# A change to a kernel

A Trainium2 kernel in Tile for eight cores. Each change is traced through the code before it is run; then its result is given, and at the end why.

## The inputs

From the reference program:

~~~python
D_MODEL = 1024
BATCH = 1
SEQ = 1024
DEPTH = 2
CHUNK = 64
Q_BLOCK = 128
D_MIX = D_MODEL
HEAD_DIM = 64
D_FOX = D_MIX // 2
FOX_HEADS = D_FOX // HEAD_DIM
D_S5 = D_MIX // 4
S5_GROUP_CH = 16
S5_GROUPS = D_S5 // S5_GROUP_CH
S5_STATE = 64
D_RET = D_MIX // 4
RET_HEADS = D_RET // HEAD_DIM
ROPE_BASE = 10000.0
EPS = 1e-6
SPLIT_SIZES = (D_FOX, D_FOX, D_FOX, FOX_HEADS, D_S5, D_RET, D_RET, D_RET, D_MIX)
D_IN_PROJ = 3 * D_FOX + FOX_HEADS + D_S5 + 3 * D_RET + D_MIX
kernel_name = 'hybrid_fox_s5_retention_block'
_drawn_inputs = setup_float32
def setup_float32(seed: int = 0) -> dict:
    key = jax.random.key(0)
    ks = jax.random.split(key, 17)
    f32 = jnp.float32
    x = jax.random.normal(ks[0], (BATCH, SEQ, D_MODEL), f32)
    norm_w = 1.0 + 0.02 * jax.random.normal(ks[1], (DEPTH, D_MODEL), f32)
    w_in = jax.random.normal(ks[2], (DEPTH, D_MODEL, D_IN_PROJ), f32) * D_MODEL ** -0.5
    fox_b_f = 3.0 + 0.5 * jax.random.normal(ks[3], (DEPTH, FOX_HEADS), f32)
    s5_a_re = -0.5 + 0.01 * jax.random.normal(ks[4], (DEPTH, S5_GROUPS, S5_STATE), f32)
    s5_a_im = (math.pi * jnp.arange(S5_STATE, dtype=f32)[None, None, :]
               + 0.01 * jax.random.normal(ks[5], (DEPTH, S5_GROUPS, S5_STATE), f32))
    s5_b_re = jax.random.normal(ks[6], (DEPTH, S5_GROUPS, S5_STATE, S5_GROUP_CH), f32) * (2 * S5_GROUP_CH) ** -0.5
    s5_b_im = jax.random.normal(ks[7], (DEPTH, S5_GROUPS, S5_STATE, S5_GROUP_CH), f32) * (2 * S5_GROUP_CH) ** -0.5
    s5_c_re = jax.random.normal(ks[8], (DEPTH, S5_GROUPS, S5_GROUP_CH, S5_STATE), f32) * S5_STATE ** -0.5
    s5_c_im = jax.random.normal(ks[9], (DEPTH, S5_GROUPS, S5_GROUP_CH, S5_STATE), f32) * S5_STATE ** -0.5
    s5_d = jax.random.normal(ks[10], (DEPTH, D_S5), f32)
    s5_log_dt = jax.random.uniform(ks[11], (DEPTH, S5_GROUPS), f32, math.log(1e-3), math.log(1e-1))
    s5_w_glu = jax.random.normal(ks[12], (DEPTH, D_S5, D_S5), f32) * D_S5 ** -0.5
    ret_gn_w = 1.0 + 0.02 * jax.random.normal(ks[13], (DEPTH, D_RET), f32)
    w_out = jax.random.normal(ks[14], (DEPTH, D_MIX, D_MODEL), f32) * (0.5 * D_MIX ** -0.5)
    final_norm_w = 1.0 + 0.02 * jax.random.normal(ks[15], (D_MODEL,), f32)
    return {'x': x, 'norm_w': norm_w, 'w_in': w_in, 'fox_b_f': fox_b_f,
            's5_a_re': s5_a_re, 's5_a_im': s5_a_im, 's5_b_re': s5_b_re, 's5_b_im': s5_b_im,
            's5_c_re': s5_c_re, 's5_c_im': s5_c_im, 's5_d': s5_d, 's5_log_dt': s5_log_dt,
            's5_w_glu': s5_w_glu, 'ret_gn_w': ret_gn_w, 'w_out': w_out, 'final_norm_w': final_norm_w}
def setup_float32(seed=0):
    import zlib
    import numpy as np
    out = dict(_drawn_inputs(seed))
    spreads = {}
    factors = {'norm_w': 5.652,
     's5_a_re': 64.0,
     's5_a_im': 64.0,
     's5_b_re': 64.0,
     's5_b_im': 64.0,
     's5_c_re': 64.0,
     's5_c_im': 64.0,
     's5_log_dt': 64.0,
     'ret_gn_w': 8.0,
     'final_norm_w': 8.195}
    for name, (base, spread) in spreads.items():
        noise = np.random.default_rng([zlib.crc32(name.encode()), seed]).standard_normal(out[name].shape)
        drawn = base * np.exp(spread * noise) if base else spread * noise
        out[name] = __import__('jax').numpy.asarray(drawn.astype(out[name].dtype))
    for name, factor in factors.items():
        out[name] = (out[name] * factor).astype(out[name].dtype)
    return out
def setup_inputs():
    return {k: jnp.asarray(v).astype(jnp.bfloat16) for k, v in setup_float32(0).items()}
~~~

## The kernel

This version passes the check below. Parts that the changes do not touch are left out, as marked.

~~~python
import math
import ml_dtypes
import numpy as np
import concourse.bass as bass
from concourse import mybir
AF = mybir.ActivationFunctionType
OP = mybir.AluOpType
AX = mybir.AxisListType.X
BF = mybir.dt.bfloat16
HF = mybir.dt.float16
F32 = mybir.dt.float32
ALL = ("core_a", "core_b", "hbm")
# ... lines 13 to 15 left out
def input_shard_spec():
    return {
# ... lines 18 to 23 left out
        "s5_d": (None, ALL),
        "s5_log_dt": (None, ALL),
    }
def _consts():
    bf, hf = ml_dtypes.bfloat16, np.float16
    c = {}
    eye = np.eye(128, dtype=np.float32)
# ... lines 31 to 37 stand in the diff
        d = m % 64
        perm[(m - d) + (d + 32) % 64, m] = 1.0
    isel = np.zeros((128, 8, 16), np.float32)
    for t in range(128):
        isel[t, t % 8, t // 8] = 1.0
    c["packh"] = np.concatenate([perm, isel.reshape(128, 128)], 1).astype(hf)
# ... lines 44 to 63 left out
def kernel(tc, ins, outs):
# ... lines 65 to 72 left out
    dma = nc.sync.dma_start
    dma2 = nc.scalar.dma_start
    cd = {k: nc.inline_tensor(val, name="cst_" + k) for k, val in _consts().items()}
    def after(inst, dep):
        tc.add_manual_dep(inst.ins, dep.ins.name,
                          mybir.DependencyInfo(mybir.DependencyClass.Sync, mybir.DependencyReason.DATA),
                          reason="keep the DMA queue free")
    with tc.sbuf_pool(name="sb", bufs=1) as sb, tc.sbuf_pool(name="wk", bufs=1) as wk, \
            tc.sbuf_pool(name="w2", bufs=2) as w2, \
            tc.psum_pool(name="psb", bufs=2) as psb, tc.psum_pool(name="pss", bufs=4) as pss:
        def big(name):
            return psb.tile([128, 1024], F32, name=name, tag="big")
        def sm(name, shape=(128, 512), dt=F32):
            return pss.tile(list(shape), dt, name=name, tag="sm")
        def T(name, shape, dt, tag=None):
            return wk.tile(list(shape), dt, name=name, tag=tag or name)
        xo = sb.tile([128, 1024], BF, name="xo")
        dma(out=xo[:], in_=x_in[0, bass.ds(pid * 128, 128), :])
        slow = dict(allow_slow_non_contiguous=True)
        identh = sb.tile([128, 128], HF, name="identh")
        are = sb.tile([128, 2], BF, name="are")
        aim = sb.tile([128, 2], BF, name="aim")
        ldt = sb.tile([128, 2], BF, name="ldt")
        nw = sb.tile([128, 2, 8], BF, name="nw")
        dma2(out=identh[:], in_=cd["identh"][:])
        dma2(out=are[:], in_=ins["s5_a_re"].rearrange("l g p -> (g p) l"), **slow)
        dma2(out=aim[:], in_=ins["s5_a_im"].rearrange("l g p -> (g p) l"), **slow)
        for gi in range(2):
# ... lines 101 to 113 stand in the diff
        W = []
        wg = sb.tile([128, 8, 1024], BF, name="wg")
        for l in range(2):
            W.append(dict(
                wa=sb.tile([128, 8, 416], BF, name=f"wa{l}"),
                wg=wg,
                wo=sb.tile([128, 8, 1024], BF, name=f"wo{l}"),
                glu=sb.tile([32, 8, 256], BF, name=f"glu{l}"),
                gn=sb.tile([128, 256], BF, name=f"gn{l}"),
# ... lines 123 to 128 stand in the diff
            segs = [(256, 2312 + hpid * 64 + own * 32, 32), (288, 2312 + hpid * 64 + 32 - own * 32, 32),
                    (320, 1544 + pid * 32, 32), (352, 1024 + pid * 64, 64),
                    (0, pid * 64, 64), (64, 512 + pid * 64, 64),
                    (128, 1800 + hpid * 64, 64), (192, 2056 + hpid * 64, 64)]
            return [eng(out=wa[:, :, dst:dst + n], in_=src[:, :, bass.ds(col, n)], allow_slow_non_contiguous=True)
                    for dst, col, n in segs]
        def load_wg(l):
            src = w_in[l, :, 2568:3592].rearrange("(k p) c -> p k c", p=128)
            return [dma(out=W[l]["wg"][:, 2 * i:2 * i + 2], in_=src[:, 2 * i:2 * i + 2]) for i in range(4)]
        def load_wo(l):
            src = ins["w_out"][l].rearrange("(k p) c -> p k c", p=128)
            r = [dma(out=W[l]["glu"][:], in_=ins["s5_w_glu"][l].rearrange("(r p) c -> p r c", p=32)),
                 dma(out=W[l]["gn"][:], in_=ins["ret_gn_w"][l:l + 1, :].partition_broadcast(128))]
            return r + [dma(out=W[l]["wo"][:, 2 * i:2 * i + 2], in_=src[:, 2 * i:2 * i + 2]) for i in (2, 3, 0, 1)]
# ... lines 143 to 162 stand in the diff
        dma(out=retf[:], in_=cd["retf"][bass.ds(hpid, 1)].rearrange("o p f -> (o p) f"))
        for s in range(4):
# ... lines 165 to 170 stand in the diff
        g.memset(halfpi[:], math.pi / 2)
        ones = sb.tile([128, 128], F32, name="ones")
        v.memset(ones[:], 1.0)
        qa = sb.tile([128, 1024], HF, name="qa")
        ka = sb.tile([128, 1024], HF, name="ka")
        v.memset(qa[64:128], 0.0)
        v.memset(ka[64:128], 0.0)
        v.memset(ka[96:97], -1.0)
        nat = sb.tile([128, 8, 161], HF, name="nat")
# ... lines 180 to 188 left out
        def tl(name, n=2, dt=F32):
            return sb.tile([128, n], dt, name=name)
        def cmul(e, or_, oi, ar, ai, br, bi, shape):
            n = int(np.prod(shape))
            tg = "v" if e is v else "g"
            def tmp(nm):
                t = T(nm + tg, [128, 256], F32)[:, 0:n]
                return t.rearrange("p (a b) -> p a b", b=shape[1]) if len(shape) == 2 else t
            t, t2, t3, t4 = (tmp(nm) for nm in ("cmt", "cmu", "cmv", "cmw"))
            e.tensor_tensor(t, ar, br, OP.mult)
            e.tensor_tensor(t2, ai, bi, OP.mult)
            e.tensor_tensor(t3, ar, bi, OP.mult)
            e.tensor_tensor(t4, ai, br, OP.mult)
            e.tensor_tensor(or_, t, t2, OP.subtract)
# ... lines 203 to 209 stand in the diff
            v.tensor_tensor(th[:], aim[:], dtt[:], OP.mult)
            v.tensor_tensor(ad[:], are[:], dtt[:], OP.mult)
            mag, mag8 = tl("mag"), tl("mag8")
            a.activation(mag[:], ad[:], AF.Exp)
            a.activation(mag8[:], ad[:], AF.Exp, scale=8.0)
            kk, rr = tl("kk"), tl("rr")
# ... lines 216 to 227 left out
            cs, sn = tl("cs"), tl("sn")
            a.activation(sn[:], rr[:], AF.Sin)
            a.activation(cs[:], ra[:], AF.Sin, scale=-1.0, bias=halfpi[:])
            pr = sb.tile([128, 2, 9], F32, name="pr")
            pi = sb.tile([128, 2, 9], F32, name="pi")
# ... lines 233 to 236 left out
            for n in (1, 2, 4):
                bc = [128, 2, n]
                cmul(v, pr[:, :, n + 1:2 * n + 1], pi[:, :, n + 1:2 * n + 1], pr[:, :, 1:n + 1], pi[:, :, 1:n + 1],
                     pr[:, :, n:n + 1].broadcast_to(bc), pi[:, :, n:n + 1].broadcast_to(bc), (2, n))
            den, lm, fr, fi, tt = tl("den"), tl("lm"), tl("fr"), tl("fi"), tl("tt")
# ... lines 242 to 246 left out
            v.tensor_tensor(fr[:], lm[:], are[:], OP.mult)
            v.tensor_tensor(tt[:], pi[:, :, 1], aim[:], OP.mult)
            v.tensor_tensor(fr[:], fr[:], tt[:], OP.add)
            v.tensor_tensor(fr[:], fr[:], den[:], OP.mult)
            v.tensor_tensor(fi[:], pi[:, :, 1], are[:], OP.mult)
            v.tensor_tensor(tt[:], lm[:], aim[:], OP.mult)
            v.tensor_tensor(fi[:], fi[:], tt[:], OP.subtract)
# ... lines 254 to 280 stand in the diff
            b3 = lambda t: t[:, l:l + 1].broadcast_to([128, 32])
            cmul(e, bb[:, 0], bb[:, 1], braw[:, l, 0], braw[:, l, 1], b3(sp_["fr"]), b3(sp_["fi"]), (32,))
            lb = sb.tile([128, 2, 15, 32], BF, name=f"lb{l}")
            e.memset(lb[:, :, 8:15, :], 0.0)
            f8 = [128, 8, 32]
            cmul(e, lb[:, 0, 0:8], lb[:, 1, 0:8], bb[:, 0].unsqueeze(1).broadcast_to(f8), bb[:, 1].unsqueeze(1).broadcast_to(f8),
                 pr[:, l, 7::-1].unsqueeze(2).broadcast_to(f8), pi[:, l, 7::-1].unsqueeze(2).broadcast_to(f8), (8, 32))
            ctp = sm("ctp", (128, 2, 32), BF)
            for ri in range(2):
                pe.transpose(ctp[:, ri], craw[:, l, ri], identb[0:32, 0:32])
            ctb = sb.tile([128, 2, 32], BF, name=f"ctb{l}")
            a.activation(ctb[:, 0], ctp[:, 0], AF.Copy)
            a.activation(ctb[:, 1], ctp[:, 1], AF.Copy, scale=-1.0)
            mo = sb.tile([128, 2, 8, 32], BF, name=f"mo{l}")
            cr_, cn_ = ctb[:, 0].unsqueeze(1).broadcast_to(f8), ctb[:, 1].unsqueeze(1).broadcast_to(f8)
            lr_, li_ = pr[:, l, 1:9].unsqueeze(2).broadcast_to(f8), pi[:, l, 1:9].unsqueeze(2).broadcast_to(f8)
# ... lines 297 to 308 stand in the diff
            lp = sm("lp", (128, 4, 128), BF)
            for st in range(2):
                for ri in range(2):
                    pe.transpose(lp[:, st * 2 + ri], lb[:, ri, 4 * st:4 * st + 4, :].rearrange("p s c -> p (s c)"), identb)
            a.activation(lbt[:].rearrange("p a b c -> p (a b) c"), lp[:], AF.Copy)
            toep = sb.tile([128, 2, 8, 32], BF, name=f"toep{l}")
            for st in range(2):
                tp = sm("tp", (128, 8, 32))
                t0 = 4 * st
                for t_ in range(t0, 8):
                    for ri in range(2):
                        j0 = 7 - t_ + 4 * st
                        pe.matmul(tp[:, t_], lhsT=lb[:, ri, j0:j0 + 4, :].rearrange("p s c -> p (s c)"),
                                  rhs=ctb[:, ri], start=(ri == 0), stop=(ri == 1))
                a.activation(toep[:, st, t0:8], tp[:, t0:8], AF.Copy)
            S5[l].update(lbt=lbt, toep=toep)
        xres = sb.tile([128, 1024], F32, name="xres")
        hall = [sb.tile([128, 8, 8, 128], HF, name=f"hall{l}") for l in range(2)]
        yf = [sb.tile([128, 8, 64], HF, name=f"yf{l}") for l in range(2)]
        yr = [sb.tile([128, 8, 32], HF, name=f"yr{l}") for l in range(2)]
# ... lines 329 to 331 left out
        with tc.collective(replica_groups=G, shared_outs=[t[:] for t in hall + yf + yr + y5 + lfr], sems=11) as cc:
# ... lines 333 to 336 left out
            def rstd2(ss, nm):
                t = T(nm + "t", [128, 1], F32)
                g.tensor_scalar(t[:], ss[:, 0:1], ss[:, 1:2], 1024.0 * EPS, OP.add, OP.add)
                r = T(nm + "r", [128, 1], F32)
                g.tensor_tensor(r[:], t[:], neghalf[:, 0:1], OP.pow)
                return r
            def norm_ag(l, x, ss):
# ... lines 344 to 350 stand in the diff
                for hh in range(2):
                    for k in range(4 * hh, 4 * hh + 4):
                        pe.transpose(hp[:, k], xn[:, 128 * k:128 * k + 128], identh[:])
                    last = v.tensor_tensor(hto[:, 4 * hh:4 * hh + 4], hp[:, 4 * hh:4 * hh + 4],
                                           nw[:, l, 4 * hh:4 * hh + 4].unsqueeze(2).broadcast_to([128, 4, 128]), OP.mult)
                n = cc.remote_dma_broadcast_einops(hall[l][:].rearrange("p r k t -> p r (k t)"),
                                                   hto[:].rearrange("p k t -> p (k t)"),
                                                   remote_sem=sems[4 * l], repeat="R p f -> S p R f")
                cc.wait_inc(sems[4 * l], n, acquire=[hall[l][:]])
                return hto, last
            def gates(l, hto):
# ... lines 362 to 369 left out
                sg = T("sg", [128, 1024], HF)
                v.scalar_tensor_tensor(sg[:], gt[:], 1.0, gp[:], OP.add, OP.mult)
                g.tensor_tensor(sg[:, 768:1024], sg[:, 768:1024], w["gn"][:], OP.mult)
                return sg
            def proj_nat(l, h, r2s):
                w = W[l]
                for r2 in r2s:
                    np_ = sm("np", (128, 2, 256))
                    for r in range(2):
# ... lines 379 to 395 stand in the diff
                    pe.matmul(fp[:], lhsT=hto[:, k], rhs=wf[:, l, k], start=(k == 0), stop=(k == 7))
                fl, mz, az, lo = (T(n_, [128, 8], F32) for n_ in ("fl", "mz", "az", "lo"))
                v.tensor_tensor(fl[:], fp[:], bfl[:, l], OP.add)
                v.scalar_tensor_tensor(az[:], fl[:], -1.0, fl[:], OP.mult, OP.min)
# ... lines 400 to 409 stand in the diff
                v.memset(ex[:, 0:1], 0.0)
                v.tensor_tensor_scan(ex[:, 1:8], ones[:, 0:7], lf[:, 0:7], 0.0, OP.mult, OP.add)
                cp = sm("cp", (128, 8))
                pe.matmul(cp[:], lhsT=tri[:], rhs=lf, start=True, stop=False)
                pe.matmul(cp[:], lhsT=ones[:], rhs=ex[:], start=False, stop=True)
                cf = T("cf", [128, 8], F32)
                v.tensor_scalar(cf[:], cp[:], 1.0 / 64, None, OP.mult)
                for i in range(3):
                    v.tensor_copy(cqk[:, :, i], cf[:])
# ... lines 419 to 439 stand in the diff
                        pe.matmul(zp[:, pl], lhsT=s5["lbt"][:, st, ri], rhs=U[:, st], start=(st == 0), stop=(st == 1))
# ... lines 441 to 456 stand in the diff
                        pe.matmul(yp[:, tt_], lhsT=s5["toep"][:, st, 4 * tt_:4 * tt_ + 4].rearrange("p t c -> p (t c)"),
                                  rhs=U[:, st], start=(st == 0), stop=False)
                    pe.matmul(yp[:, tt_], lhsT=s5["ddg"][:], rhs=U[:, tt_], start=False, stop=False)
                    for ri in range(2):
                        pe.matmul(yp[:, tt_], lhsT=s5["mo"][:, ri, 4 * tt_:4 * tt_ + 4].rearrange("p t c -> p (t c)"),
                                  rhs=X[:, ri], start=False, stop=(ri == 1))
# ... lines 463 to 470 stand in the diff
                    v.scalar_tensor_tensor(sv[:, :, q, :], y2[32 * q:32 * q + 32], 1.0, yp[32 * q:32 * q + 32],
                                           OP.add, OP.mult)
                n = cc.remote_dma_broadcast_einops(y5[l][:], s5s[:], remote_sem=sems[4 * l + 1],
# ... lines 474 to 527 stand in the diff
                v.tensor_scalar(mu[:], mu[:], 1.0 / 64, None, OP.mult)
                oc = T("oc", [128, 8, 64], F32)
# ... lines 530 to 540 stand in the diff
            mxa = T("mxa", [128, 8], HF)
            PAIRS = [(i, j) for i in range(8) for j in range(i + 1)]
# ... lines 543 to 549 stand in the diff
                pe.matmul(sn_[:, nk - 128:nk], lhsT=identb, rhs=maskn, start=False, stop=True)
                v.reduce_max(mxa[:, i:i + 1], sn_[:, 0:nk], axis=AX)
            def fox_max(hh):
                mxp = sm("mxp", (128, 4, 128), HF)
                for i in range(4):
                    pe.transpose(mxp[96:97, i], mxa[:, 4 * hh + i:4 * hh + i + 1], identh[:])
                v.tensor_copy(qa[96:97, 512 * hh:512 * hh + 512], mxp[96:97].rearrange("p a b -> p (a b)"))
            def fox_sT(c):
                sT = sm("sT", (128, 4, 128))
                for b_, (i, j) in enumerate(PAIRS[4 * c:4 * c + 4]):
                    pe.matmul(sT[:, b_], lhsT=ka[0:97, 128 * j:128 * j + 128], rhs=qa[0:97, 128 * i:128 * i + 128],
                              start=True, stop=(j < i))
                    if j == i:
                        pe.matmul(sT[:, b_], lhsT=identb, rhs=maskt, start=False, stop=True)
                P = w2.tile([128, 4, 128], BF, name="P", tag="P", bufs=4)
                a.activation(P[:], sT[:], AF.Exp, scale=64.0)
                return P
            def fox_pv(c, P, pvs):
                for b_, (i, j) in enumerate(PAIRS[4 * c:4 * c + 4]):
                    if i % 4 == 0 and j == 0:
                        pvs.append(sm("pv", (128, 4, 65)))
                    pe.matmul(pvs[-1][:, i % 4], lhsT=P[:, b_], rhs=nat[:, j, 96:161], start=(j == 0), stop=(j == i))
            def fox_norm(hh, pv, fs):
                rc = w2.tile([128, 4], F32, name="rc", tag="rc")
                v.reciprocal(rc[:], pv[:, :, 64])
                v.tensor_tensor(fs[:, 4 * hh:4 * hh + 4], pv[:, :, 0:64], rc[:].unsqueeze(2).broadcast_to([128, 4, 64]),
                                OP.mult)
            def glu(l, sg, yg):
                zg = sm("zg", (128, 256))
                for r in range(8):
                    pe.matmul(zg[:], lhsT=y5[l][:, r], rhs=W[l]["glu"][:, r], start=(r == 0), stop=(r == 7))
                tg = T("tg", [128, 256], HF)
                a.activation(tg[:], zg[:], AF.Tanh, scale=0.25)
                yn5 = sm("yn5", (128, 8, 32), BF)
                for r in range(8):
                    pe.transpose(yn5[:, r], y5[l][:, r], identb[0:32, 0:32])
                t5 = T("t5", [128, 256], BF)
                v.scalar_tensor_tensor(t5[:], tg[:], 1.0, yn5[:].rearrange("p r c -> p (r c)"), OP.add, OP.mult)
                v.tensor_tensor(yg[:, 512:768], t5[:], sg[:, 512:768], OP.mult)
            def outproj_part(l, yg, yT, po, ks, first, last):
# ... lines 590 to 599 left out
                if first:
                    for k in ks:
                        for nn in range(2):
                            pe.matmul(po[:, 512 * nn:512 * nn + 512], lhsT=yT[:, k], rhs=W[l]["wo"][:, k, 512 * nn:512 * nn + 512],
                                      start=(k == ks[0]), stop=False)
                else:
                    for nn in range(2):
# ... lines 607 to 676 stand in the diff
                for nn in range(2):
# ... lines 678 to 683 stand in the diff
            v.scalar_tensor_tensor(of[:], xres[:], rs[:], fw32[:], OP.mult, OP.mult)
# ... lines 685 to 687 stand in the diff
~~~

## The check

Each version is built for the chip and then run in the instruction-level simulator with its race detector on. The run must end, and the outputs must be finite and agree with the reference within bounds. A version can fail by a data race, a semaphore race, a deadlock, NaN or inf, wrong values, a read of memory that it has not written, or a refusal by the build. The simulator fills memory that was never written with NaN and refuses most reads of bytes that still belong to an earlier tile. Tile gives a tile its slot at its first write; tiles of one tag take their slots in the order in which the code first writes them, while other ready work may be reordered; a deadlock over slots is found when the kernel is built. The race detector takes semaphore waits and drains, with what follows from them, as order. Queue order serves between TensorE's matmuls and transposes, except in the row-tile case below; on another engine it does not order a compute instruction's write after an earlier compute instruction's read, whatever the distance. It also counts as data races, when nothing orders them, two engines on one PSUM bank and 32-partition quadrant, reads included; two matmuls from different row tiles of one tiling mode into one bank and quadrant; and two Pool instructions in which different Q7 cores both read or both write the same 16 partitions, the cores being counted from each operand's start partition. A wait on an engine's compute instruction covers its earlier compute instructions. Most reads of SBUF or PSUM bytes last written under another tensor's name are refused, padding included.

## Change 1, to the kernel above

~~~diff
--- before.py
+++ after.py
@@ -31,7 +31,10 @@
     i = np.arange(128)
     c["identh"] = eye.astype(hf)
     maskn = np.where(i[None, :] > i[:, None], -1e30, 0.0)
-    c["packb"] = np.concatenate([eye, maskn, maskn.T], 1).astype(bf)
+    grp = np.zeros((128, 4))
+    grp[0:64, 0] = grp[64:128, 1] = 1.0
+    grp[0:16, 2] = grp[16:32, 3] = 1.0
+    c["packb"] = np.concatenate([eye, maskn, maskn.T, grp], 1).astype(bf)
     c["tri"] = (i[:, None] <= i[None, :]).astype(np.float32)
     perm = np.zeros((128, 128), np.float32)
     for m in range(128):
@@ -101,13 +104,14 @@
             dma2(out=ldt[64 * gi:64 * gi + 64, :],
                  in_=ins["s5_log_dt"][:, gi:gi + 1].rearrange("l g -> g l").partition_broadcast(64), **slow)
         dma2(out=nw[:], in_=ins["norm_w"].rearrange("l (k p) -> p l k", p=128), **slow)
-        packb = sb.tile([128, 384], BF, name="packb")
+        packb = sb.tile([128, 388], BF, name="packb")
         packh = sb.tile([128, 256], HF, name="packh")
         tri = sb.tile([128, 128], F32, name="tri")
         rope = sb.tile([128, 2, 1024], HF, name="rope")
         retc = sb.tile([128, 256], HF, name="retc")
         retf = sb.tile([128, 2], F32, name="retf")
         identb, maskn, maskt = packb[:, 0:128], packb[:, 128:256], packb[:, 256:384]
+        gmask = sb.tile([128, 4], F32, name="gmask")
         perm, isel = packh[:, 0:128], packh[:, 128:256]
         cost, sint = rope[:, 0], rope[:, 1]
         dect, wqt = retc[:, 0:128], retc[:, 128:256]
@@ -123,6 +127,8 @@
             ))
         bfl = sb.tile([128, 2, 8], BF, name="bfl")
         wf = sb.tile([128, 2, 8, 8], BF, name="wf")
+        bcmp = sb.tile([128, 2, 2, 16], BF, name="bcmp")
+        ccmp = sb.tile([32, 2, 2, 64], BF, name="ccmp")
         def load_wa(l, eng=dma):
             wa = W[l]["wa"]
             src = w_in[l].rearrange("(k p) c -> p k c", p=128)
@@ -143,20 +149,15 @@
         dma(out=bfl[:], in_=ins["fox_b_f"][:, :].partition_broadcast(128), **slow)
         for l in range(2):
             dma(out=wf[:, l], in_=w_in[l, :, 1536:1544].rearrange("(k p) c -> p k c", p=128), **slow)
+        dma2(out=packb[:], in_=cd["packb"][:])
+        for ri, nm in enumerate(("re", "im")):
+            dma(out=bcmp[:, :, ri], in_=ins["s5_b_" + nm].rearrange("l g p h -> (g p) l h"), **slow)
+            dma(out=ccmp[:, :, ri], in_=ins["s5_c_" + nm].rearrange("l g h p -> (g h) l p"), **slow)
         load_wa(0)
         dma(out=tri[:], in_=cd["tri"][:])
-        dma(out=packb[:], in_=cd["packb"][:])
         braw = sb.tile([128, 2, 2, 32], BF, name="braw")
         craw = sb.tile([32, 2, 2, 128], BF, name="craw")
         draw = sb.tile([128, 2], BF, name="draw")
-        v.memset(braw[:], 0.0)
-        v.memset(craw[:], 0.0)
-        for gi in range(2):
-            for ri, nm in enumerate(("re", "im")):
-                dma(out=braw[64 * gi:64 * gi + 64, :, ri, 16 * gi:16 * gi + 16],
-                    in_=ins["s5_b_" + nm][:, gi].rearrange("l p h -> p l h"), **slow)
-                dma(out=craw[16 * gi:16 * gi + 16, :, ri, 64 * gi:64 * gi + 64],
-                    in_=ins["s5_c_" + nm][:, gi].rearrange("l h p -> h l p"), **slow)
         dma(out=packh[:], in_=cd["packh"][:])
         dma(out=rope[:], in_=cd["rope"].rearrange("p (a t) -> p a t", a=2))
         dma(out=retc[:], in_=cd["retc"][bass.ds(hpid, 1)].rearrange("o p f -> (o p) f"))
@@ -165,6 +166,7 @@
             dma(out=draw[32 * s:32 * s + 32, :], in_=ins["s5_d"].rearrange("l c -> c l"), **slow)
         fw = sb.tile([128, 1024], BF, name="fw")
         fw32 = sb.tile([128, 1024], BF, name="fw32")
+        gsc = sb.tile([64, 64, 7], F32, name="gsc")
         neghalf = sb.tile([128, 8], F32, name="neghalf")
         g.memset(neghalf[:], -0.5)
         halfpi = sb.tile([128, 1], F32, name="halfpi")
@@ -203,7 +205,35 @@
             e.tensor_tensor(oi, t3, t4, OP.add)
         S5 = [None, None]
         sp_ = {}
+        def s5_tables():
+            er, ei, cs, sn = (sp_[k] for k in ("er", "ei", "cs", "sn"))
+            qr, qi = [cs], [sn]
+            for n in range(3):
+                r2, i2 = tl(f"qr{n}"), tl(f"qi{n}")
+                cmul(v, r2[:], i2[:], qr[-1][:], qi[-1][:], qr[-1][:], qi[-1][:], (2,))
+                qr.append(r2)
+                qi.append(i2)
+            v.memset(er[:, :, 0:1], 1.0)
+            v.memset(ei[:, :, 0:1], 0.0)
+            v.tensor_copy(er[:, :, 1], qr[-1][:])
+            v.tensor_copy(ei[:, :, 1], qi[-1][:])
+            wr_, wi_ = qr[-1], qi[-1]
+            n = 2
+            while n < 128:
+                r2, i2 = tl(f"wr{n}"), tl(f"wi{n}")
+                cmul(v, r2[:], i2[:], wr_[:], wi_[:], wr_[:], wi_[:], (2,))
+                wr_, wi_ = r2, i2
+                bc = [128, 2, n]
+                cmul(v, er[:, :, n:2 * n], ei[:, :, n:2 * n], er[:, :, 0:n], ei[:, :, 0:n],
+                     wr_[:].unsqueeze(2).broadcast_to(bc), wi_[:].unsqueeze(2).broadcast_to(bc), (2, n))
+                n *= 2
+            v.tensor_copy(sp_["s2a"][:, :, 0], ei[:])
+            v.tensor_scalar(sp_["s2a"][:, :, 1], ei[:], -1.0, None, OP.mult)
         def s5_common():
+            v.tensor_copy(gmask[:], packb[:, 384:388])
+            for gi in range(2):
+                v.tensor_scalar(braw[:, :, :, 16 * gi:16 * gi + 16], bcmp[:], gmask[:, gi:gi + 1], None, OP.mult)
+                v.tensor_scalar(craw[:, :, :, 64 * gi:64 * gi + 64], ccmp[:], gmask[0:32, 2 + gi:3 + gi], None, OP.mult)
             dtt = tl("dtt")
             a.activation(dtt[:], ldt[:], AF.Exp)
             th, ad = tl("th"), tl("ad")
@@ -254,27 +284,8 @@
             v.tensor_tensor(fi[:], fi[:], den[:], OP.mult)
             er = sb.tile([128, 2, 128], F32, name="er")
             ei = sb.tile([128, 2, 128], F32, name="ei")
-            qr, qi = [cs], [sn]
-            for n in range(3):
-                r2, i2 = tl(f"qr{n}"), tl(f"qi{n}")
-                cmul(g, r2[:], i2[:], qr[-1][:], qi[-1][:], qr[-1][:], qi[-1][:], (2,))
-                qr.append(r2)
-                qi.append(i2)
-            g.memset(er[:, :, 0:1], 1.0)
-            g.memset(ei[:, :, 0:1], 0.0)
-            g.tensor_copy(er[:, :, 1], qr[-1][:])
-            g.tensor_copy(ei[:, :, 1], qi[-1][:])
-            wr_, wi_ = qr[-1], qi[-1]
-            n = 2
-            while n < 128:
-                r2, i2 = tl(f"wr{n}"), tl(f"wi{n}")
-                cmul(g, r2[:], i2[:], wr_[:], wi_[:], wr_[:], wi_[:], (2,))
-                wr_, wi_ = r2, i2
-                bc = [128, 2, n]
-                cmul(g, er[:, :, n:2 * n], ei[:, :, n:2 * n], er[:, :, 0:n], ei[:, :, 0:n],
-                     wr_[:].unsqueeze(2).broadcast_to(bc), wi_[:].unsqueeze(2).broadcast_to(bc), (2, n))
-                n *= 2
-            sp_.update(pr=pr, pi=pi, fr=fr, fi=fi, er=er, ei=ei, mag8=mag8)
+            s2a = sb.tile([128, 2, 2, 128], F32, name="s2a")
+            sp_.update(s2a=s2a, pr=pr, pi=pi, fr=fr, fi=fi, er=er, ei=ei, mag8=mag8, cs=cs, sn=sn)
         def s5_prep(l, e):
             pr, pi, er, ei, mag8 = (sp_[k] for k in ("pr", "pi", "er", "ei", "mag8"))
             bb = sb.tile([128, 2, 32], F32, name=f"bb{l}")
@@ -297,12 +308,9 @@
             cmul(e, mo[:, 1], mo[:, 0], cn_, cr_, lr_, li_, (8, 32))
             ddg = sb.tile([128, 128], BF, name=f"ddg{l}")
             g.tensor_tensor(ddg[:], identh[:], draw[:, l:l + 1].broadcast_to([128, 128]), OP.mult)
-            s2 = sb.tile([128, 2, 128], F32, name=f"s2_{l}")
-            g.tensor_copy(s2[:, 0], ei[:, l])
-            g.tensor_scalar(s2[:, 1], ei[:, l], -1.0, None, OP.mult)
             mg = sb.tile([128, 128], F32, name=f"mg{l}")
             g.tensor_copy(mg[:], mag8[:, l:l + 1].broadcast_to([128, 128]))
-            S5[l] = dict(lb=lb, ctb=ctb, ddg=ddg, mo=mo, er=er[:, l], ei=ei[:, l], s2=s2, mg=mg)
+            S5[l] = dict(lb=lb, ctb=ctb, ddg=ddg, mo=mo, er=er[:, l], mg=mg)
         def s5_prep_pe(l):
             lb, ctb = S5[l]["lb"], S5[l]["ctb"]
             lbt = sb.tile([128, 2, 2, 128], BF, name=f"lbT{l}")
@@ -344,7 +352,7 @@
                 rs = rstd2(ss, "rsn")
                 xn = T("xn", [128, 1024], HF, "xnn")
                 hp = sm("hp", (128, 8, 128), HF)
-                hto = w2.tile([128, 8, 128], HF, name="hto", tag="hto")
+                hto = w2.tile([128, 8, 128], HF, name="hto", tag="hto", bufs=1)
                 for hh in range(2):
                     c = slice(512 * hh, 512 * hh + 512)
                     v.tensor_scalar(xn[:, c], x[:, c], rs[:], 32.0, OP.mult, OP.mult)
@@ -379,17 +387,15 @@
                         for k in range(8):
                             pe.matmul(np_[:, r, 0:160], lhsT=h[:, 2 * r2 + r, k], rhs=w["wa"][:, k, 256:416],
                                       start=(k == 0), stop=(k == 7))
-                    if r2 % 2 == 0:
-                        a.activation(nat[:, 2 * r2:2 * r2 + 2, 0:160], np_[:, :, 0:160], AF.Copy)
-                    else:
-                        v.tensor_copy(nat[:, 2 * r2:2 * r2 + 2, 0:160], np_[:, :, 0:160])
-            def proj_chan(l, h, c0, nm):
-                p_ = big(nm)
-                for nn in range(2):
-                    for k in range(8):
-                        pe.matmul(p_[:, 512 * nn:512 * nn + 512], lhsT=W[l]["wa"][:, k, c0:c0 + 128],
-                                  rhs=h[:, 4 * nn:4 * nn + 4, k, :], start=(k == 0), stop=(k == 7))
-                return p_
+                    a.activation(nat[:, 2 * r2:2 * r2 + 2, 0:160], np_[:, :, 0:160], AF.Copy)
+            def proj_chan(l, h, c0, p_, nn):
+                for k in range(8):
+                    pe.matmul(p_[:, 512 * nn:512 * nn + 512], lhsT=W[l]["wa"][:, k, c0:c0 + 128],
+                              rhs=h[:, 4 * nn:4 * nn + 4, k, :], start=(k == 0), stop=(k == 7))
+            def qk_evac(qk, nn):
+                c = slice(512 * nn, 512 * nn + 512)
+                a.activation(qa[0:64, c], qk[0:64, c], AF.Copy, scale=1.0 / 64)
+                a.activation(ka[0:64, c], qk[64:128, c], AF.Copy, scale=0.125)
             def forget_send(l, hto):
                 fp = sm("fp", (128, 8))
                 for k in range(8):
@@ -400,10 +406,11 @@
                 v.tensor_scalar(mz[:], fl[:], 0.0, None, OP.min)
                 a.activation(az[:], az[:], AF.Exp)
                 a.activation(az[:], az[:], AF.Ln, bias=1.0)
-                v.tensor_tensor(lo[:], mz[:], az[:], OP.subtract)
+                last = v.tensor_tensor(lo[:], mz[:], az[:], OP.subtract)
                 n = cc.remote_dma_broadcast_einops(lfr[l][:], lo[:].unsqueeze(2), remote_sem=sems[9 + l],
                                                    rearrange="R p S f -> S p R f")
                 cc.wait_inc(sems[9 + l], n, acquire=[lfr[l][:]])
+                return last
             def forget(l):
                 lf = lfr[l][:, :, 0]
                 ex = T("ex", [128, 8], F32)
@@ -419,21 +426,24 @@
                     if i < 2:
                         v.tensor_tensor(cf[:], cf[:], cqk[:, :, i], OP.subtract)
                 v.tensor_scalar(cqk[:, :, 35:38], cqk[:, :, 0:3], -1.0, None, OP.mult)
+            def forget_rows():
                 p_ = sm("cqp", (128, 8, 128), HF)
                 for r in range(8):
                     pe.transpose(p_[64:102, r], cqk[:, r], identh[:])
                 a.activation(qa[64:70].rearrange("p (r t) -> p r t", r=8), p_[64:70], AF.Copy)
                 v.tensor_copy(ka[64:70].rearrange("p (r t) -> p r t", r=8), p_[96:102])
-            def s5_run(l):
-                s5 = S5[l]
+            Z = {}
+            def s5_a(l):
                 up = sm("up", (128, 2, 128))
                 for r in range(8):
                     for s in range(8):
                         pe.matmul(up[32 * (s % 4):32 * (s % 4) + 32, s // 4, 16 * r:16 * r + 16],
                                   lhsT=nat[:, r, 64:96], rhs=isel[:, 16 * s:16 * s + 16], start=True, stop=True,
                                   tile_position=(0, 32 * (s % 4)))
-                U = T("U", [128, 2, 128], HF)
-                a.activation(U[:], up[:], AF.Copy)
+                Z["U"] = T("U", [128, 2, 128], HF)
+                a.activation(Z["U"][:], up[:], AF.Copy)
+            def s5_b(l):
+                s5, U, s2 = S5[l], Z["U"], sp_["s2a"][:, l]
                 zp = sm("zp", (128, 3, 128))
                 for pl, ri in enumerate((0, 1, 0)):
                     for st in range(2):
@@ -441,16 +451,22 @@
                 t1, t2, ws = (T(n_, [128, 2, 128], F32) for n_ in ("t1", "t2", "ws"))
                 erb = s5["er"].unsqueeze(1).broadcast_to([128, 2, 128])
                 v.tensor_tensor(t1[:], zp[:, 0:2], erb, OP.mult)
-                v.tensor_tensor(t2[:], zp[:, 1:3], s5["s2"][:], OP.mult)
+                v.tensor_tensor(t2[:], zp[:, 1:3], s2, OP.mult)
                 g.tensor_tensor(t1[:], t1[:], t2[:], OP.add)
+                Z.update(t1=t1, t2=t2, ws=ws, erb=erb)
+            def s5_c(l):
+                s5, s2, t1, t2, ws = S5[l], sp_["s2a"][:, l], Z["t1"], Z["t2"], Z["ws"]
                 for ri in range(2):
                     v.tensor_tensor_scan(ws[:, ri], s5["mg"][:], t1[:, ri], 0.0, OP.mult, OP.add)
-                g.tensor_tensor(t1[:], ws[:], erb, OP.mult)
-                g.tensor_tensor(t2[:, 0], ws[:, 1], s5["s2"][:, 1], OP.mult)
-                g.tensor_tensor(t2[:, 1], ws[:, 0], s5["s2"][:, 0], OP.mult)
+                g.tensor_tensor(t1[:], ws[:], Z["erb"], OP.mult)
+                g.tensor_tensor(t2[:, 0], ws[:, 1], s2[:, 1], OP.mult)
+                g.tensor_tensor(t2[:, 1], ws[:, 0], s2[:, 0], OP.mult)
                 X = T("X", [128, 2, 128], BF)
                 g.memset(X[:, :, 0:1], 0.0)
                 g.tensor_tensor(X[:, :, 1:128], t1[:, :, 0:127], t2[:, :, 0:127], OP.add)
+                Z["X"] = X
+            def s5_d(l):
+                s5, U, X = S5[l], Z["U"], Z["X"]
                 yp = sm("yp", (128, 2, 128))
                 for tt_ in range(2):
                     for st in range(tt_ + 1):
@@ -463,8 +479,13 @@
                 y2 = T("y2", [128, 2, 128], F32, "t1")
                 a.activation(y2[:], yp[:], AF.Square)
                 g.tensor_scalar(y2[:], y2[:], 0.044715, 1.0, OP.mult, OP.add)
+                Z.update(yp=yp, y2=y2)
+            def s5_e(l):
+                yp, y2 = Z["yp"], Z["y2"]
                 v.tensor_tensor(y2[:], y2[:], yp[:], OP.mult)
                 a.activation(y2[:], y2[:], AF.Tanh, scale=math.sqrt(2.0 / math.pi))
+            def s5_f(l):
+                yp, y2 = Z["yp"], Z["y2"]
                 s5s = w2.tile([32, 8, 128], BF, name="s5s", tag="s5s", bufs=1)
                 sv = s5s[:].rearrange("p r (c t q) -> p t q (r c)", t=2, q=4)
                 for q in range(4):
@@ -474,54 +495,55 @@
                                                    rearrange="R p S f -> S p R f")
                 cc.wait_inc(sems[4 * l + 1], n, acquire=[y5[l][:]])
             R = {}
-            def ret_a(rp):
-                rx = T("rx", [128, 1024], HF)
-                a.activation(rx[:], rp[:], AF.Copy)
-                ra_ = T("ra_", [128, 1024], HF)
-                g.tensor_tensor(ra_[:], rx[:], cost, OP.mult)
-                rb_ = T("rb_", [128, 1024], HF)
-                for nn in range(2):
-                    swp = sm("swp")
-                    c = slice(512 * nn, 512 * nn + 512)
-                    pe.matmul(swp[:], lhsT=perm, rhs=rx[:, c], start=True, stop=True)
-                    v.tensor_tensor(rb_[:, c], swp[:], sint[:, c], OP.mult)
-                rq, rk, qp = (T(n_, [64, 1024], HF) for n_ in ("rq", "rk", "qp"))
-                v.tensor_tensor(rk[:], ra_[64:128], rb_[64:128], OP.add)
-                v.tensor_tensor(rq[:], ra_[0:64], rb_[0:64], OP.add)
-                g.tensor_tensor(qp[:].rearrange("p (r t) -> p r t", r=8), rq[:].rearrange("p (r t) -> p r t", r=8),
-                                wqt[0:64].unsqueeze(1).broadcast_to([64, 8, 128]), OP.mult)
-                R.update(rq=rq, rk=rk, qp=qp)
-            def ret_b():
-                rq, rk = R["rq"], R["rk"]
+            def ret_rx(rp, nn):
+                c = slice(512 * nn, 512 * nn + 512)
+                if nn == 0:
+                    R.update({n_: T(n_, [128, 1024], HF) for n_ in ("rx", "ra_", "rb_")})
+                    R.update({n_: T(n_, [64, 1024], HF) for n_ in ("rq", "rk", "qp")})
+                a.activation(R["rx"][:, c], rp[:, c], AF.Copy)
+                v.tensor_tensor(R["ra_"][:, c], R["rx"][:, c], cost[:, c], OP.mult)
+            def ret_swp(nn):
+                c = slice(512 * nn, 512 * nn + 512)
+                ra_, rb_, rq, rk, qp = (R[k] for k in ("ra_", "rb_", "rq", "rk", "qp"))
+                swp = sm("swp")
+                pe.matmul(swp[:], lhsT=perm, rhs=R["rx"][:, c], start=True, stop=True)
+                v.tensor_tensor(rb_[:, c], swp[:], sint[:, c], OP.mult)
+                v.tensor_tensor(rk[:, c], ra_[64:128, c], rb_[64:128, c], OP.add)
+                v.tensor_tensor(rq[:, c], ra_[0:64, c], rb_[0:64, c], OP.add)
+                g.tensor_tensor(qp[:, c].rearrange("p (r t) -> p r t", r=4), rq[:, c].rearrange("p (r t) -> p r t", r=4),
+                                wqt[0:64].unsqueeze(1).broadcast_to([64, 4, 128]), OP.mult)
+            def ret_k():
+                rk = R["rk"]
                 rkp = sm("rkp", (128, 8, 64), HF)
                 for r in range(8):
                     pe.transpose(rkp[:, r], rk[:, 128 * r:128 * r + 128], identh[0:64, 0:64])
-                rkn = T("rkn", [128, 8, 64], HF)
-                a.activation(rkn[:], rkp[:], AF.Copy, scale=retf[:, 0:1])
-                stp = sm("stp", (128, 7, 64))
+                R["rkn"] = T("rkn", [128, 8, 64], HF)
+                a.activation(R["rkn"][:], rkp[:], AF.Copy, scale=retf[:, 0:1])
+            def ret_st():
+                rkn = R["rkn"]
+                stp = sm("stp", (128, 64, 7))
                 for i in range(7):
-                    pe.matmul(stp[0:64, i], lhsT=rkn[:, i], rhs=nat[:, i, 0:64], start=True, stop=True)
-                st_ = T("st_", [64, 7, 64], HF)
-                v.tensor_copy(st_[:, 0], stp[0:64, 0])
-                for i in range(1, 7):
-                    v.scalar_tensor_tensor(st_[:, i], st_[:, i - 1], retf[0:64, 1:2], stp[0:64, i], OP.mult, OP.add)
-                As = []
-                for hh in range(2):
-                    sp = sm("sp", (128, 4, 128))
-                    for i in range(4):
-                        r = 4 * hh + i
-                        pe.matmul(sp[:, i], lhsT=rk[:, 128 * r:128 * r + 128], rhs=rq[:, 128 * r:128 * r + 128],
-                                  start=True, stop=True)
-                    A = w2.tile([128, 4, 128], HF, name="A", tag="A")
-                    v.tensor_tensor(A[:], sp[:], dect.unsqueeze(1).broadcast_to([128, 4, 128]), OP.mult)
-                    As.append(A)
-                R.update(st=st_, As=As)
-            def ret_c(l):
+                    pe.matmul(stp[0:64, :, i], lhsT=rkn[:, i], rhs=nat[:, i, 0:64], start=True, stop=True)
+                st_ = T("st_", [64, 64, 7], HF)
+                v.tensor_tensor_scan(st_[:].rearrange("p e i -> p (e i)"), gsc[:].rearrange("p e i -> p (e i)"),
+                                     stp[0:64].rearrange("p e i -> p (e i)"), 0.0, OP.mult, OP.add)
+                R.update(st=st_, As=[])
+            def ret_A(hh):
+                rq, rk = R["rq"], R["rk"]
+                sp = sm("sp", (128, 4, 128))
+                for i in range(4):
+                    r = 4 * hh + i
+                    pe.matmul(sp[:, i], lhsT=rk[:, 128 * r:128 * r + 128], rhs=rq[:, 128 * r:128 * r + 128],
+                              start=True, stop=True)
+                A = w2.tile([128, 4, 128], HF, name="A", tag="A")
+                v.tensor_tensor(A[:], sp[:], dect.unsqueeze(1).broadcast_to([128, 4, 128]), OP.mult)
+                R["As"].append(A)
+            def ret_o():
                 op_ = sm("op_", (128, 8, 64))
                 for r in range(8):
                     pe.matmul(op_[:, r], lhsT=R["As"][r // 4][:, r % 4], rhs=nat[:, r, 0:64], start=True, stop=(r == 0))
                     if r:
-                        pe.matmul(op_[:, r], lhsT=R["qp"][:, 128 * r:128 * r + 128], rhs=R["st"][:, r - 1],
+                        pe.matmul(op_[:, r], lhsT=R["qp"][:, 128 * r:128 * r + 128], rhs=R["st"][:, :, r - 1],
                                   start=False, stop=True)
                 mu = T("mu", [128, 8], F32)
                 v.reduce_sum(mu[:], op_[:], axis=AX)
@@ -530,11 +552,13 @@
                 v.tensor_tensor(oc[:], op_[:], mu[:].unsqueeze(2).broadcast_to([128, 8, 64]), OP.subtract)
                 sq = T("sq", [128, 8, 64], F32)
                 a.activation(sq[:], oc[:], AF.Square)
+                R.update(oc=oc, sq=sq)
+            def ret_n(l):
                 s2_ = T("s2_", [128, 8], F32)
-                v.reduce_sum(s2_[:], sq[:], axis=AX)
+                v.reduce_sum(s2_[:], R["sq"][:], axis=AX)
                 rg = rstd_of(s2_[:], 64.0, 8, "rg")
-                rs_ = w2.tile([128, 8, 32], HF, name="rsend", tag="rsend")
-                g.tensor_tensor(rs_[:], oc[:, :, 0:32], rg[:].unsqueeze(2).broadcast_to([128, 8, 32]), OP.mult)
+                rs_ = w2.tile([128, 8, 32], HF, name="rsend", tag="rsend", bufs=1)
+                g.tensor_tensor(rs_[:], R["oc"][:, :, 0:32], rg[:].unsqueeze(2).broadcast_to([128, 8, 32]), OP.mult)
                 n = cc.remote_dma_broadcast_einops(yr[l][:], rs_[:], remote_sem=sems[4 * l + 2],
                                                    rearrange="R p S f -> S p R f")
                 cc.wait_inc(sems[4 * l + 2], n, acquire=[yr[l][:]])
@@ -543,7 +567,7 @@
             def fox_nat(i):
                 qs = slice(128 * i, 128 * i + 128)
                 nk = 128 * (i + 1)
-                sn_ = big("sn_")
+                sn_ = sm("sn_") if i < 4 else big("sn_")
                 for c0 in range(0, nk, 512):
                     c1_ = min(nk, c0 + 512)
                     pe.matmul(sn_[:, c0:c1_], lhsT=qa[0:70, qs], rhs=ka[0:70, c0:c1_], start=True, stop=(c1_ != nk))
@@ -607,70 +631,97 @@
                         for k in ks:
                             pe.matmul(po[:, 512 * nn:512 * nn + 512], lhsT=yT[:, k], rhs=W[l]["wo"][:, k, 512 * nn:512 * nn + 512],
                                       start=False, stop=(k == ks[-1]))
+            sched = tc.manual_schedule(engines={mybir.EngineType.PE, mybir.EngineType.Activation,
+                                                mybir.EngineType.DVE, mybir.EngineType.Pool})
+            sched.__enter__()
             ss = T("ss", [128, 2], F32)
             for nn in range(2):
                 sumsq(xo, slice(512 * nn, 512 * nn + 512), ss, nn)
             x = xo
             for l in range(2):
                 hto, last = norm_ag(l, x, ss)
-                forget_send(l, hto)
+                lo = forget_send(l, hto)
                 if l == 0:
-                    a.activation(xres[:], xo[:], AF.Copy)
                     for d_ in load_wg(0) + load_wo(0):
-                        after(d_, last)
+                        after(d_, lo)
                     s5_common()
                     s5_prep(0, v)
+                    a.activation(xres[:], xo[:], AF.Copy)
+                    s5_tables()
+                    v.memset(gsc[:], 0.0)
+                    v.tensor_scalar(gsc[:, :, 1:7], gsc[:, :, 1:7], retf[0:64, 1:2], None, OP.add)
+                    s5_prep(1, g)
                 h = hall[l]
                 if l == 1:
                     sg = gates(l, hto)
-                s5_prep_pe(l)
+                    s5_prep_pe(l)
                 proj_nat(l, h, range(4))
+                rp, qk = big("rp"), big("qk")
+                proj_chan(l, h, 128, rp, 0)
+                ret_rx(rp, 0)
+                s5_a(l)
+                proj_chan(l, h, 128, rp, 1)
+                ret_rx(rp, 1)
+                if l == 0:
+                    s5_prep_pe(l)
+                s5_b(l)
+                ret_swp(0)
+                s5_c(l)
                 forget(l)
-                s5_run(l)
-                rp = proj_chan(l, h, 128, "rp")
-                ret_a(rp)
-                qk = proj_chan(l, h, 0, "qk")
-                for nn in range(2):
-                    c = slice(512 * nn, 512 * nn + 512)
-                    a.activation(qa[0:64, c], qk[0:64, c], AF.Copy, scale=1.0 / 64)
-                    v.tensor_scalar(ka[0:64, c], qk[64:128, c], 0.125, None, OP.mult)
+                proj_chan(l, h, 0, qk, 0)
+                qk_evac(qk, 0)
+                forget_rows()
+                ret_swp(1)
+                proj_chan(l, h, 0, qk, 1)
+                qk_evac(qk, 1)
                 fs = w2.tile([128, 8, 64], HF, name="fs", tag="fs", bufs=1)
                 yg = T("yg", [128, 1024], BF)
                 yT = T("yT", [128, 8, 128], BF)
+                ret_k()
                 for i in range(4):
                     fox_nat(i)
+                s5_d(l)
+                ret_st()
                 fox_max(0)
-                ret_b()
-                for i in range(4, 8):
-                    fox_nat(i)
-                fox_max(1)
-                ret_c(l)
+                fox_nat(4)
+                s5_e(l)
+                ret_A(0)
+                fox_nat(5)
+                s5_f(l)
+                ret_A(1)
+                fox_nat(6)
                 if l == 0:
                     sg = gates(l, hto)
+                Ps = [fox_sT(0), fox_sT(1)]
+                fox_nat(7)
+                ret_o()
+                fox_max(1)
                 pvs = []
-                P_ = fox_sT(0)
-                for c in range(9):
-                    Pn = fox_sT(c + 1) if c < 8 else None
-                    fox_pv(c, P_, pvs)
-                    P_ = Pn
-                    if c == 2:
-                        fox_norm(0, pvs[0], fs)
+                fox_pv(0, Ps[0], pvs)
+                Ps.append(fox_sT(2))
+                fox_pv(1, Ps[1], pvs)
+                ret_n(l)
+                Ps.append(fox_sT(3))
+                fox_pv(2, Ps[2], pvs)
+                fox_norm(0, pvs[0], fs)
+                for c in range(4, 9):
+                    Ps.append(fox_sT(c))
+                    if c == 5:
+                        glu(l, sg, yg)
+                    fox_pv(c - 1, Ps[c - 1], pvs)
+                po = big("po")
+                v.tensor_tensor(yg[:, 768:1024], yr[l][:].rearrange("p r c -> p (r c)"), sg[:, 768:1024], OP.mult)
+                fox_pv(8, Ps[8], pvs)
                 fox_norm(1, pvs[1], fs)
                 n = cc.remote_dma_broadcast_einops(yf[l][:], fs[:], remote_sem=sems[4 * l + 3],
                                                    rearrange="R p S f -> S p R f")
                 cc.wait_inc(sems[4 * l + 3], n, acquire=[yf[l][:]])
-                glu(l, sg, yg)
+                outproj_part(l, yg, yT, po, (4, 5, 6, 7), True, False)
                 if l == 0:
-                    s5_prep(1, g)
                     load_wa(1)
                     load_wg(1)
                     load_wo(1)
                     dma(out=fw[:], in_=ins["final_norm_w"].rearrange("(o d) -> o d", o=1).partition_broadcast(128))
-                v.tensor_tensor(yg[:, 768:1024], yr[l][:].rearrange("p r c -> p (r c)"), sg[:, 768:1024], OP.mult)
-                if l == 1:
-                    g.tensor_scalar(fw32[:], fw[:], 32.0, None, OP.mult)
-                po = big("po")
-                outproj_part(l, yg, yT, po, (4, 5, 6, 7), True, False)
                 v.tensor_tensor(yg[:, 0:512], yf[l][:].rearrange("p r c -> p (r c)"), sg[:, 0:512], OP.mult)
                 outproj_part(l, yg, yT, po, (0, 1, 2, 3), False, True)
                 ss = T("ss", [128, 2], F32)
@@ -678,6 +729,8 @@
                     c = slice(512 * nn, 512 * nn + 512)
                     v.tensor_tensor(xres[:, c], xres[:, c], po[:, c], OP.add)
                     sumsq(xres, c, ss, nn)
+                if l == 1:
+                    g.tensor_scalar(fw32[:], fw[:], 32.0, None, OP.mult)
                 x = xres
             rs = rstd2(ss, "rsf")
             of = T("of", [128, 1024], BF, "yg")
@@ -685,3 +738,4 @@
             n = cc.remote_dma_broadcast_einops(oall, of[:], remote_sem=sems[8], repeat="R p f -> S p R f")
             cc.wait_inc(sems[8], n, acquire=[hall[0][:]])
             dma(out=out[0].rearrange("(r p) d -> p r d", p=128), in_=oall)
+            sched.__exit__(None, None, None)
~~~

### Trace

1. Hunks in order.
- Host constants: `packb` gains four mask columns, 388 wide.
- Tiles: `packb` resized; new `gmask`, `bcmp`, `ccmp`, `gsc`. Eight strided loads of `braw`/`craw` and two memsets become four compact loads; the `packb` load moves to `dma2`.
- `s5_tables` (DVE) replaces Pool code in `s5_common`; masked products fill `braw` and `craw`; `s2a` replaces `s2_{l}`.
- `hto` and `rsend` go to `bufs=1`.
- `proj_nat` evacuates on ACT only; `proj_chan` takes a half; `qk_evac` is new.
- `forget_send` returns `last`; `forget_rows` splits off.
- `s5_run` becomes `s5_a`..`s5_f`; retention becomes `ret_rx`..`ret_n`, its recurrence now one scan.
- `fox_nat` uses tag `sm` for i<4.
- The main loop is reordered inside `tc.manual_schedule` over PE, ACT, DVE and Pool; `fw32` moves later.

2. Are `braw` and `craw` wholly written without the memsets? `braw[:, :, :, 16 * gi:16 * gi + 16]` covers columns 0:16 and 16:32 on 128 partitions. Mask column 0 is 1 on partitions 0-63, column 1 on 64-127, so group 0 keeps its first block and zero elsewhere. `craw[:, :, :, 64 * gi:...]` covers 0:64 and 64:128 on 32 rows; `gmask[0:32, 2 + gi:3 + gi]` selects rows 0-15, then 16-31. The sources `(g p) l h` and `(g h) l p` merge, since g's stride is 64·16 or 16·64. Every byte has a writer under its own name, with the old block-diagonal values.

3. Does `gmask` read loaded bytes? `v.tensor_copy(gmask[:], packb[:, 384:388])` follows the DMA of all 388 columns. The slices `identb`, `maskn`, `maskt` keep 0:384. The fp32 pointer scalars start at partition 0, as do the streams. No quadrant mismatch arises.

4. `s5_tables` runs after `s5_prep(0, v)`, while `S5[0]` already holds `er[:, l]`. Is something read before its write? `s5_prep` only stores that view; its products use `pr`, `pi`, `fr`, `fi`. The first read of `er` outside `s5_tables` is in `s5_b`, later in code. Doubling: n=2 writes 2:4 from 0:2, n=64 writes 64:128 from 0:64. Temporaries need 2·64=128 of 256 columns. `s2a[:, :, 0]` and `[:, :, 1]` receive `ei` and `-ei`; `s2a[:, l]` matches the old `s2`.

5. Is the scan the same recurrence? `gsc` is zeroed, then i=1..6 get `retf[0:64,1:2]`. Flattened as (e i), e=0 runs i=0..6; e=1, i=0 multiplies the old state by 0 and restarts with `stp`. So `st[e,i] = g*st[e,i-1] + stp[e,i]`, the old formula. The last group e=63 restarts likewise. `stp` is 64·7·4=1792 bytes, inside one 2 KiB bank. Each matmul writes 64 columns at step 7, `start=True, stop=True`; the Trainium skill's PSUM page says such a start clears bits and not data, so the earlier columns stay. All 448 columns are written. `ret_o` reads `[:, :, r - 1]`, [64,64], correct. The state is now not rounded to fp16 between steps, a slight gain.

6. The scan writes fp16. Can a builder check object? The other printed scans write fp32. The engine computes in fp32 according to the VectorE page of the Trainium skill; this output is one element per step, not a collapsed sum. Nothing printed shows a refusal, though this stays a residual risk.

7. PSUM banks: `rp` spans two banks, one per 512-column half. `ret_rx(rp, 0)` reads bank 0 on ACT while PE may fill bank 1: distinct. `qk_evac` reads on ACT only. `yp` is read by ACT for `Square`, then by DVE after `y2`, which Pool produced from that result; the reads are ordered. `s5_f` takes `y2` and `yp` at the same start 32q.

8. Can the `sm` slots (4) lock under fixed order? `yp` is held from `s5_d` to `s5_f`; meanwhile `stp`, `mxp` and the first `sp` are written: four in total. `fox_nat(4)` and `(5)` use `big`. `s5_f` precedes `ret_A(1)`, so `yp`'s last reader stands in the code before a fifth writer. Each of `stp`, `mxp`, `sp` has its reader in the same helper.

9. Later: `op_` is read within `ret_o`. `pv` for i<4 opens in chunk 0; chunk 2 holds pairs 8..11, (3,2),(3,3),(4,0),(4,1), so the second opens before `fox_norm(0)`. Then two are held and `sT` tiles use the others. At c=5 one `pv` is held, with `sT(5)`, `zg`, `yn5`: four at most, and `sT(5)` frees after its Exp. No cycle.

10. `big` has two slots. `rp` then `qk`; `sn_` 4,5,6, the gate tile, `sn_` 7, `po`: every reader stands earlier in the code than the next writer. `P` has 4 slots: P(4) follows `fox_pv(0)`. `A` has 2, both read in `ret_o`.

11. Are query rows ready? Chunks 0 and 1 use i up to 3, served by `fox_max(0)`; chunk 2 reaches i=4 after `fox_max(1)`. `fox_nat(0)` follows both halves of `qk_evac` and `forget_rows`. Row 96 of `ka` and zero rows come from the setup memsets.

12. With `hto` at one buffer, layer 1's write waits for layer 0's `gates` and send, both earlier in code. `rsend` likewise waits for an old send. `y2` shares tag `t1`; the last reader of `t1`, the `X` add, precedes `s5_d`.

13. Pool: `qp` starts at partition 0 in all operands, as do `s5_prep(1, g)` operands, so the cores match. `ra_` moves to DVE. The DVE sums `ra_[64:128]`, `rb_[64:128]` share a quadrant.

14. Cross-core: every core sends `y5`, `yr` and `lfr` before its own waits on them, in one order, with unchanged semaphores. `after(d_, lo)` waits on a DVE op that depends on no later load.

15. Space: `gsc` 1792, `ccmp` 512, `bcmp` 128, small pads; `hto` gives back 2048 and `rsend` 512; `s2a` equals the two old tiles. Net about zero.

16. No fault followed. The riskiest access is the scan over strided `stp`, closed by the zeros in `gsc[:, :, 0]` and the complete column writes; the tightest slot count is closed by the readers of `stp`, `mxp` and `sp`, each in the same helper as its tile. The forecast is a pass, with fixed-order scheduling and the fp16 scan as residual doubts.

Verdict before the run: it passes the check (chance of passing: 80 in 100).

### Result

The version passed the check.

## Why change 1 passed

A near version read memory that it had not written, or went out of bounds:

~~~text
concourse.bass_interp.WorkerFailure: Worker process crashed during simulation: 1 (exit code 1), 2 (exit code 1), 3 (exit code 1), 4 (exit code 1), 5 (exit code 1), 6 (exit code 1), 7 (exit code 1), 8 (exit code 1)
Worker 1 raised RuntimeError: Attempt to read data for sbuf tensor X_1554 (id: 285) accessed memory that's potentially conflicting with
- X_847 (line 91, id: 226)
(The other workers' errors are in this exception's `raised`, and on stderr.)
~~~

From that version to this one:

~~~diff
--- before.py
+++ after.py
@@ -463,6 +463,5 @@
                 g.tensor_tensor(t2[:, 1], ws[:, 0], s2[:, 0], OP.mult)
                 X = T("X", [128, 2, 128], BF)
-                if l == 0:
-                    g.memset(X[:, :, 0:1], 0.0)
+                g.memset(X[:, :, 0:1], 0.0)
                 g.tensor_tensor(X[:, :, 1:128], t1[:, :, 0:127], t2[:, :, 0:127], OP.add)
                 Z["X"] = X
~~~

The place where this change could most easily have broken is column 0 of `X`. In `s5_c`, `X = T("X", [128, 2, 128], BF)` is a fresh tile each layer under one tag with one slot, and the Pool add writes only `X[:, :, 1:128]`. `s5_d` then reads the whole row, `rhs=X[:, ri]`, as the carried state of every chunk. The line `g.memset(X[:, :, 0:1], 0.0)` supplies the missing column on both trips of the layer loop.

The near version put that memset under `if l == 0:`. On layer 1 the new tile took over the bytes of layer 0's, and column 0 was still last written under the earlier name. The message says so: reading `X_1554` "accessed memory that's potentially conflicting with" `X_847`. The two names fit the layer 1 and layer 0 tiles, and the reading instruction, likely the `s5["mo"]` matmul, is not named.

The deciding rule is the checker's, stated with the check and shown by the message: most reads of bytes last written under another tensor's name are refused. The zeros left in the slot would have been the right value on a chip, if nothing else used the slot (not run).

The other large risk, `braw` and `craw` without memsets, closes because the masked products write every column.

The trace in hindsight. One wording in the trace is unsupported and one holds for a single layer only. Step 5, "The last group e=63 restarts likewise", holds, but "not rounded to fp16 between steps, a slight gain" rests on an unprinted scan rule. Step 9, "chunk 2 holds pairs 8..11, (3,2),(3,3),(4,0),(4,1)", is right: pairs 6 to 9 precede i=4, so pair 8 is (3,2). Step 10's "`sn_` 4,5,6, the gate tile, `sn_` 7" is true for layer 0 only; on layer 1 `gates` comes before `rp`. Its gate tile's pool is in left-out lines. Step 12 met `X` only through the tag of `t1` and never checked column 0, the place the near version shows. Steps 2, 5 and 8 close real risks. The pass settles the fp16 scan and fixed-order doubts for build and simulator.

To carry over. When a helper that makes a fresh tile per layer is split up, check that each trip writes every byte that is later read, under the new tile's own name, boundary columns included.
